# A change to a kernel

A Trainium2 kernel in Tile for eight cores. Each change is traced through the code before it is run; then its result is given, and at the end why.

## The inputs

From the reference program:

~~~python
D_MODEL = 1024
BATCH = 1
SEQ = 256
DEPTH = 2
BLOCK = 128
EPS = 1e-6
ROPE_BASE = 10000.0
MLA_HEADS = 8
MLA_NOPE = 64
MLA_ROPE = 32
MLA_V = 64
MLA_Q_RANK = 384
MLA_KV_RANK = 256
RET_HEADS = 8
RET_DK = 64
RET_DV = 128
SWA_HEADS = 16
SWA_KV_HEADS = 2
SWA_DIM = 64
WINDOW = 128
SB_HEADS = 8
SB_DIM = 64
D_FF = 3584
N_EXPERTS = 8
TOP_K = 2
MOE_BLOCK = 256
AB_SPLITS = (MLA_Q_RANK, MLA_KV_RANK, MLA_ROPE, RET_HEADS * RET_DK, RET_HEADS * RET_DK, RET_HEADS * RET_DV, RET_HEADS * RET_DV)
AB_IN = sum(AB_SPLITS)
AB_MIX = MLA_HEADS * MLA_V + RET_HEADS * RET_DV
CD_SPLITS = (SWA_HEADS * SWA_DIM, SWA_KV_HEADS * SWA_DIM, SWA_KV_HEADS * SWA_DIM, SB_HEADS * SB_DIM, SB_HEADS * SB_DIM, SB_HEADS * SB_DIM)
CD_IN = sum(CD_SPLITS)
CD_MIX = SWA_HEADS * SWA_DIM + SB_HEADS * SB_DIM
kernel_name = "hybrid_mla_retention_swa_stickbreak_moe"
_drawn_inputs = setup_float32
def setup_float32(seed: int = 0) -> dict:
    key = jax.random.key(0)
    ks = iter(jax.random.split(key, 32))
    NE = (DEPTH + 1) // 2
    NO = DEPTH // 2
    def w(shape, fan_in):
        return jax.random.normal(next(ks), shape, jnp.float32) * (fan_in ** -0.5)
    def gain(shape):
        return 1.0 + 0.02 * jax.random.normal(next(ks), shape, jnp.float32)
    return {
        'x': jax.random.normal(next(ks), (BATCH, SEQ, D_MODEL), jnp.float32),
        'ab_norm': gain((NE, D_MODEL)),
        'ab_w_in': w((NE, D_MODEL, AB_IN), D_MODEL),
        'mla_q_norm': gain((NE, MLA_Q_RANK)),
        'mla_w_uq': w((NE, MLA_Q_RANK, MLA_HEADS * (MLA_NOPE + MLA_ROPE)), MLA_Q_RANK),
        'mla_kv_norm': gain((NE, MLA_KV_RANK)),
        'mla_w_ukv': w((NE, MLA_KV_RANK, MLA_HEADS * (MLA_NOPE + MLA_V)), MLA_KV_RANK),
        'ret_gn': gain((NE, RET_HEADS * RET_DV)),
        'ab_w_out': w((NE, AB_MIX, D_MODEL), AB_MIX),
        'ffn_norm': gain((NE, D_MODEL)),
        'ffn_w_gate': w((NE, D_MODEL, D_FF), D_MODEL),
        'ffn_w_up': w((NE, D_MODEL, D_FF), D_MODEL),
        'ffn_w_down': w((NE, D_FF, D_MODEL), D_FF),
        'cd_norm': gain((NO, D_MODEL)),
        'cd_w_in': w((NO, D_MODEL, CD_IN), D_MODEL),
        'swa_sinks': 0.5 * jax.random.normal(next(ks), (NO, SWA_HEADS), jnp.float32),
        'cd_w_out': w((NO, CD_MIX, D_MODEL), CD_MIX),
        'moe_norm': gain((NO, D_MODEL)),
        'moe_router': w((NO, D_MODEL, N_EXPERTS), D_MODEL),
        'moe_w_gate': w((NO, N_EXPERTS, D_MODEL, D_FF), D_MODEL),
        'moe_w_up': w((NO, N_EXPERTS, D_MODEL, D_FF), D_MODEL),
        'moe_w_down': w((NO, N_EXPERTS, D_FF, D_MODEL), D_FF),
        'final_norm': gain((D_MODEL,)),
    }
def setup_float32(seed=0):
    import zlib
    import numpy as np
    out = dict(_drawn_inputs(seed))
    spreads = {}
    factors = {'mla_q_norm': 8.0,
     'mla_kv_norm': 3.275,
     'ret_gn': 3.955,
     'cd_norm': 3.147,
     'swa_sinks': 26.665,
     'final_norm': 7.989,
     'ffn_norm': 3.0,
     'moe_norm': 4.513}
    for name, (base, spread) in spreads.items():
        noise = np.random.default_rng([zlib.crc32(name.encode()), seed]).standard_normal(out[name].shape)
        drawn = base * np.exp(spread * noise) if base else spread * noise
        out[name] = __import__('jax').numpy.asarray(drawn.astype(out[name].dtype))
    for name, factor in factors.items():
        out[name] = (out[name] * factor).astype(out[name].dtype)
    return out
def setup_inputs():
    return {k: jnp.asarray(v).astype(jnp.bfloat16) for k, v in setup_float32(0).items()}
~~~

## The kernel

This version passes the check below. Parts that the changes do not touch are left out, as marked.

~~~python
import numpy as np
from concourse import mybir
import concourse.bass as bass
BF = mybir.dt.bfloat16
F16 = mybir.dt.float16
F32 = mybir.dt.float32
I32 = mybir.dt.int32
ALU = mybir.AluOpType
ACT = mybir.ActivationFunctionType
AX = mybir.AxisListType
ALL8 = ("core_a", "core_b", "hbm")
EPS = 1e-6
G8 = [list(range(8))]
NOSYNC = mybir.DependencyInfo(mybir.DependencyClass.NoSync, mybir.DependencyReason.DATA)
SYNC = mybir.DependencyInfo(mybir.DependencyClass.Sync, mybir.DependencyReason.DATA)
def input_shard_spec():
    col = (None, None, ALL8)
    return {
        "mla_w_uq": col,
        "mla_w_ukv": col,
        "ret_gn": (None, ALL8),
        "ffn_norm": (None, ALL8),
# ... lines 23 to 33 left out
def _tables():
    import ml_dtypes
    t = np.arange(256, dtype=np.float32)
    def cs(half):
        inv = (10000.0 ** (-np.arange(half, dtype=np.float32) / half)).astype(np.float32)
        a = t[None, :] * inv[:, None]
        return np.cos(a), np.sin(a)
# ... lines 41 to 68 left out
    D = np.zeros((8, 128, 512), np.float32)
# ... lines 70 to 81 left out
def kernel(tc, ins, outs, dbg=None):
    nc = tc.nc
    out = outs[0]
    V, S, T, P, Y = nc.vector, nc.scalar, nc.tensor, nc.gpsimd, nc.sync
# ... lines 86 to 91 left out
    def dump(name, ap):
        if dbg is not None:
            dbg(name, ap)
    from contextlib import ExitStack
    es = ExitStack()
    ET = mybir.EngineType
    es.enter_context(tc.manual_schedule(engines={ET.PE, ET.Activation, ET.DVE, ET.SP}))
    cp = es.enter_context(tc.sbuf_pool(name="cst", bufs=1))
    wp = es.enter_context(tc.sbuf_pool(name="wst", bufs=14))
    ap_ = es.enter_context(tc.sbuf_pool(name="acts", bufs=1))
    wk = es.enter_context(tc.sbuf_pool(name="work", bufs=2))
    pp = es.enter_context(tc.psum_pool(name="ps", bufs=8))
    def ps(shape, dt=F32, nm="ps"):
        return pp.tile(shape, dt, name=nm, tag="ps")
    def wt(shape, dt=BF, nm="w"):
        return wp.tile(shape, dt, name=nm, tag="w")
    NLE, SIL = "natural_log_exp_and_others", "silu_and_others"
    def warm(n_):
        w_ = ps([128, 512], nm="warm")
        for _ in range(n_):
            T.matmul(w_[:], zt[:, 0:128], zt[:], start=True, stop=True)
    def table(n_):
        S.preload_act_table_set(n_)
    zt = cp.tile([128, 512], BF, name="zt")
    V.memset(zt[:], 0.0)
    x_sb = ap_.tile([128, 2, 1024], BF, name="x_sb", tag="x")
    xin = ins["x"][0].rearrange("(j p) d -> p j d", p=128)
    for j in range(2):
        Y.dma_start(out=x_sb[:, j, :], in_=xin[:, j, :])
    B = cp.tile([128, 1024], BF, name="B")
# ... lines 122 to 124 left out
    Gab = ap_.tile([1, 1024], BF, name="Gab", tag="act")
    S.dma_start(out=Gab[:], in_=ins["ab_norm"][0:1, :])
    Gq = ap_.tile([1, 672], BF, name="Gq", tag="bqk")
    S.dma_start(out=Gq[:, 0:384], in_=ins["mla_q_norm"][0:1, :])
    S.dma_start(out=Gq[:, 384:640], in_=ins["mla_kv_norm"][0:1, :])
    Gown = cp.tile([1, 384], BF, name="Gown")
# ... lines 131 to 137 left out
    C = cp.tile([128, 384], F32, name="C")
# ... lines 139 to 144 left out
    wuq = cp.tile([84, 5, 96], BF, name="wuq")
    wukv = cp.tile([84, 4, 128], BF, name="wukv")
# ... lines 147 to 156 left out
    A = cp.tile([128, 1232], F16, name="A")
# ... lines 158 to 160 left out
    Dt = cp.tile([128, 2, 256], F16, name="Dt")
    PC = cp.tile([128, 20], F32, name="PC")
    gnb = cp.tile([128, 128], BF, name="gnb")
    xo = cp.tile([128, 2, 128], BF, name="xo")
    sink = cp.tile([128, 2], BF, name="sink")
    rtr = cp.tile([128, 8], BF, name="rtr")
    ones_bf = cp.tile([128, 1], BF, name="ones_bf")
    P.memset(ones_bf[:], 1.0)
    epst = cp.tile([128, 1], F32, name="epst")
    P.memset(epst[:], EPS)
    ones32 = cp.tile([128, 1], F32, name="ones32")
    P.memset(ones32[:], 1.0)
    zrow = zt[0:1, :]
    wfg = wt([128, 8, 448], nm="wfg")
    wfu = wt([128, 8, 448], nm="wfu")
# ... lines 176 to 180 left out
    jobs = []
    def job(dst, src_):
        jobs.append((dst, src_))
    job(wvg[:, :, 0:128], win[:, :, bass.ds(pid * 128 + 1696, 128)])
    job(wvg[:, :, 128:256], win[:, :, bass.ds(pid * 128 + 2720, 128)])
# ... lines 186 to 196 left out
    job(woA, ao[bass.ds(pid * 64, 64), :])
    for w_, n_ in ((wfg, "ffn_w_gate"), (wfu, "ffn_w_up")):
        s_ = ins[n_][0].rearrange("(k p) f -> p k f", p=128)
        for h_ in range(2):
            job(w_[:, 4 * h_:4 * h_ + 4, :], s_[:, 4 * h_:4 * h_ + 4, :])
    n_b = len(jobs)
    s_ = ins["ffn_w_down"][0].rearrange("(m p) f -> p m f", p=112)
# ... lines 204 to 219 left out
    for j in range(7):
        for lst, n_ in ((mg, "moe_w_gate"), (mu, "moe_w_up")):
            a = wt([128, 8, 512], nm=f"{n_}{j}")
            for h_ in range(2):
                e_, c_ = divmod(2 * j + h_, 7)
                job(a[:, :, 256 * h_:256 * h_ + 256], ins[n_][0, e_, :, 256 * c_:256 * c_ + 256].rearrange("(k p) f -> p k f", p=128))
            lst.append(a)
    wd = [ins["moe_w_down"][0, e_].rearrange("(m p) f -> p m f", p=128) for e_ in range(2)]
    def down_tile(nm, m0, cuts, f0, f1):
        a = wt([128, cuts[-1], f1 - f0], nm=nm)
        for a0, a1 in zip(cuts, cuts[1:]):
            e_, r_ = divmod(m0 + a0, 14)
            job(a[:, a0:a1, :], wd[e_][:, r_:r_ + a1 - a0, f0:f1])
        return a
    for j in range(6):
        md.append(down_tile(f"mda{j}", 5 * j, (0, 2, 3) if j == 5 else (0, 4, 5) if j == 2 else (0, 3, 5), 0, 768))
    mdb = [down_tile("mdb0", 0, (0, 8, 14, 16), 768, 1024), down_tile("mdb1", 16, (0, 8, 10, 12), 768, 1024)]
    cur = [0]
    gate = [None]
    mark = cp.tile([1, 16], F32, name="mark")
    mark_i = [0]
    def set_gate():
        m_ = P.memset(mark[:, mark_i[0]:mark_i[0] + 1], 0.0)
        mark_i[0] += 1
        tc.add_manual_dep(m_.ins, cc.last_trigger.ins.name, NOSYNC, reason="marks the trigger's issue")
        gate[0] = m_
    def issue(n, to=None):
        for _ in range(to - cur[0] if to is not None else n):
            if cur[0] >= len(jobs):
                return
            d_, s_ = jobs[cur[0]]
            cur[0] += 1
            ld = Y.dma_start(out=d_, in_=s_)
            if gate[0] is not None:
                tc.add_manual_dep(ld.ins, gate[0].ins.name, SYNC, reason="load after exchange")
    bA = ap_.tile([128, 8, 256], F16, name="bA")
    bB = ap_.tile([128, 8, 256], F16, name="bB")
    R1 = ap_.tile([128, 7168], BF, name="R1")
# ... lines 258 to 260 left out
    h3T = ap_.tile([128, 8, 32], F16, name="h3T")
    sA = [ap_.tile([128, 8, 2], F32, name=f"sA{i}") for i in range(2)]
    rA = ap_.tile([128, 8, 18], F32, name="rA")
# ... lines 264 to 269 left out
    sem_i = [0]
    def gather(dst, src):
        s = cc.sems[sem_i[0]]
        sem_i[0] += 1
        n = cc.remote_dma_broadcast_einops(dst[:], src, remote_sem=s, repeat="R p f -> S p R f")
        cc.wait_inc(s, n, acquire=[dst[:]])
    def a2a(dst, src):
        s = cc.sems[sem_i[0]]
        sem_i[0] += 1
        n = cc.remote_dma_broadcast_einops(dst[:], src, remote_sem=s, rearrange="R p S f -> S p R f")
        cc.wait_inc(s, n, acquire=[dst[:]])
    def pow_rs(dst, src, n, scale=None):
        S.activation(out=dst, in_=src, func=ACT.Ln, scale=1.0 / n if scale is None else scale, bias=epst[0:dst.shape[0], 0:1])
        S.activation(out=dst, in_=dst, func=ACT.Exp, scale=-0.5)
    warm(8)
    pgab = ps([128, 8], nm="pgab")
    for k in range(8):
        T.matmul(pgab[:, k:k + 1], Gab[0:1, 128 * k:128 * k + 128], ones_bf[0:1, :], start=True, stop=True)
    gab32 = cp.tile([128, 8], F32, name="gab32")
    V.tensor_copy(out=gab32[:], in_=pgab[:])
    xT = ap_.tile([128, 8, 256], F16, name="xT", tag="t2")
    ptx = [ps([128, 2, 256], BF, "ptx") for _ in range(4)]
    pl = ps([84, 256], nm="pl")
    def lat_mm(k):
        T.matmul(pl[:], wlat[:, k, :], xT[:, k, :], start=k == 0, stop=k == 7)
    for q in range(4):
# ... lines 296 to 298 left out
        for k in (2 * q, 2 * q + 1):
            if k % 2 == 0 or k == 1:
                V.tensor_scalar(out=xT[:, k, :], in0=ptx[q][:, k % 2, :], scalar1=gab32[:, k:k + 1], scalar2=None, op0=ALU.mult)
            else:
                S.activation(out=xT[:, k, :], in_=ptx[q][:, k % 2, :], func=ACT.Copy, scale=gab32[:, k:k + 1])
    for k in range(8):
        lat_mm(k)
    ssx = ap_.tile([128, 2], F32, name="ssx")
    junk = ap_.tile([128, 1024], BF, name="junk", tag="junk")
    for j in range(2):
        S.activation(out=junk[:], in_=x_sb[:, j, :], func=ACT.Square, accum_out=ssx[:, j:j + 1])
    Gf = ap_.tile([1, 1024], BF, name="Gf", tag="junk")
    jobs.insert(n_a, (Gf[:], ins["final_norm"][:].rearrange("(o f) -> o f", o=1)))
    r0 = ap_.tile([128, 2], F32, name="r0")
    pow_rs(r0[:], ssx[:], 1024)
    lmine = ap_.tile([84, 256], F16, name="lmine")
    p_ = V.tensor_copy(out=lmine[:], in_=pl[:])
    gather(lat, lmine[:])
    set_gate()
    issue(0, n_c + 4)
    dump("xT", xT)
# ... lines 320 to 328 left out
    wqs = ap_.tile([128, 8, 128], BF, name="wqs", tag="e5")
# ... lines 330 to 337 left out
    gq32 = cp.tile([84, 8], F32, name="gq32")
    V.tensor_copy(out=gq32[:], in_=pgq[:])
    WQ = ap_.tile([84, 5, 128], F16, name="WQ", tag="f1")
    WK = ap_.tile([84, 4, 128], F16, name="WK", tag="f2")
    WV = ap_.tile([84, 4, 64], F16, name="WV")
    P.memset(WK[:, 0:3, 64:128], 0.0)
    V.tensor_tensor(out=WQ[:, :, 0:96], in0=wuq[:], in1=gq32[:, 0:5].unsqueeze(2).broadcast_to([84, 5, 96]), op=ALU.mult)
    S.activation(out=WQ[:, :, 96:112], in_=WQ[:, :, 80:96], func=ACT.Copy)
    S.activation(out=WQ[:, :, 112:128], in_=WQ[:, :, 64:80], func=ACT.Copy)
    V.tensor_tensor(out=WK[:, :, 0:64], in0=wukv[:, :, 0:64], in1=gq32[:, 4:8].unsqueeze(2).broadcast_to([84, 4, 64]), op=ALU.mult)
    V.tensor_tensor(out=WV[:], in0=wukv[:, :, 64:128], in1=gq32[:, 4:8].unsqueeze(2).broadcast_to([84, 4, 64]), op=ALU.mult)
    P.tensor_copy(out=WK[:, 3, 64:128], in_=selm)
    r0q = ap_.tile([128, 2], F32, name="r0q")
    V.tensor_tensor(out=r0q[:], in0=r0[:], in1=r0[:], op=ALU.mult)
    r0n = ap_.tile([128, 2, 2], F32, name="r0n")
    V.tensor_scalar(out=r0n[:, :, 0], in0=r0q[:], scalar1=1.0 / 384, scalar2=None, op0=ALU.mult)
    V.tensor_scalar(out=r0n[:, :, 1], in0=r0q[:], scalar1=1.0 / 256, scalar2=None, op0=ALU.mult)
    r0m = ap_.tile([128, 2], F32, name="r0m")
    V.tensor_scalar(out=r0m[:], in0=r0[:], scalar1=-1.0, scalar2=None, op0=ALU.mult)
# ... lines 357 to 359 left out
    t1 = wk.tile([128, 256], F32, name="t1", tag="t1")
    t2 = wk.tile([128, 256], F32, name="t2", tag="t2")
    V.tensor_tensor(out=t1[:], in0=pqk[:, 0, :], in1=cosr, op=ALU.mult)
    sql = ap_.tile([84, 8, 256], BF, name="sql", tag="t1")
    S.activation(out=sql[:, 0:3, :], in_=lat[:, 0:3, :], func=ACT.Square)
    V.tensor_tensor(out=sql[:, 3:8, :], in0=lat[:, 3:8, :], in1=lat[:, 3:8, :], op=ALU.mult)
# ... lines 366 to 375 left out
    qT = ap_.tile([96, 256], F16, name="qT", tag="f8")
    kT = ap_.tile([96, 256], F16, name="kT", tag="f9")
    sc = float(96 ** -0.5)
    u1 = wk.tile([128, 256], F32, name="u1", tag="t1")
    u2 = wk.tile([128, 256], F32, name="u2", tag="t2")
    V.tensor_tensor(out=u1[64:128, :], in0=pQ[64:128, :], in1=csm[64:128, :], op=ALU.mult)
    msr = ap_.tile([128, 2, 2], F32, name="msr")
    V.tensor_tensor(out=msr[:], in0=pst[:], in1=r0n[:], op=ALU.mult)
    rqk = ap_.tile([128, 2, 2], F32, name="rqk")
    pow_rs(rqk[:], msr[:], 1)
    S.activation(out=qT[0:64, :], in_=pQ[0:64, :], func=ACT.Copy)
    csr = ap_.tile([128, 256], F32, name="csr", tag="e1")
    V.tensor_tensor(out=csr[64:128, :], in0=csm[64:128, :], in1=pb0[64:128, :], op=ALU.mult)
    V.tensor_tensor(out=rqk[:], in0=rqk[:], in1=r0[:].unsqueeze(2).broadcast_to([128, 2, 2]), op=ALU.mult)
    rkh = ap_.tile([128, 2], BF, name="rkh")
    rkl = ap_.tile([128, 2], BF, name="rkl")
    V.tensor_copy(out=rkh[:], in_=rqk[:, :, 1])
    V.tensor_tensor(out=rkl[:], in0=rqk[:, :, 1], in1=rkh[:], op=ALU.subtract)
# ... lines 394 to 397 left out
    V.tensor_tensor(out=u2[64:128, :], in0=pK[64:128, :], in1=csr[64:128, :], op=ALU.mult)
    kbs = ap_.tile([64, 256], F32, name="kbs", tag="e4")
    S.activation(out=kbs[:], in_=pbk[:], func=ACT.Copy)
    V.tensor_tensor(out=qT[64:96, :], in0=u1[64:96, :], in1=u1[96:128, :], op=ALU.add)
    V.tensor_tensor(out=kT[64:96, :], in0=u2[64:96, :], in1=u2[96:128, :], op=ALU.add)
    rqs = ap_.tile([128, 2], F32, name="rqs")
    V.tensor_tensor(out=kT[0:64, :], in0=pK[0:64, :], in1=kbs[:], op=ALU.mult)
    V.tensor_scalar(out=rqs[:], in0=rqk[:, :, 0], scalar1=sc, scalar2=None, op0=ALU.mult)
    V.tensor_tensor(out=t2[:], in0=pqk[:, 1, :], in1=sinr, op=ALU.mult)
    QT = ap_.tile([64, 256], F16, name="QT", tag="f5")
    KT = ap_.tile([64, 256], F16, name="KT", tag="f6")
    P.tensor_tensor(out=QT[:], in0=t1[0:64, :], in1=t2[0:64, :], op=ALU.add)
    P.tensor_tensor(out=KT[:], in0=t1[64:128, :], in1=t2[64:128, :], op=ALU.add)
    for k in range(8):
        T.matmul(pv[0][:], xT[:, k, 0:128], wvg[:, k, :], start=k == 0, stop=k == 7)
    pvm = ps([128, 2, 64], nm="pvm")
    Vm = ap_.tile([128, 2, 64], F16, name="Vm", tag="f10")
# ... lines 415 to 421 left out
    Vr = ap_.tile([128, 2, 128], F16, name="Vr", tag="f4")
    sg = ap_.tile([128, 2, 128], F32, name="sg", tag="e3")
    eg = ap_.tile([128, 2, 128], F32, name="eg", tag="e2")
# ... lines 425 to 429 left out
    gown32 = cp.tile([128, 3], F32, name="gown32")
    V.tensor_copy(out=gown32[:], in_=pgo[:, 0:3])
    gfin32 = cp.tile([128, 8], F32, name="gfin32")
    V.tensor_copy(out=gfin32[:], in_=pgo[:, 3:11])
# ... lines 434 to 443 left out
    mx = ap_.tile([128, 2], F32, name="mx")
    sm = ap_.tile([128, 2], F32, name="sm")
    p16 = [wk.tile([128, 256], F16, name="p16", tag="p16s") for _ in range(2)]
    S.activation(out=eg[:, 0, :], in_=pv[0][:, 128:256], func=ACT.Exp, scale=r0m[:, 0:1])
    S.activation(out=Vr[:, 0, :], in_=pv[0][:, 0:128], func=ACT.Copy, scale=r0q[:, 0:1])
    for j in range(2):
        n = 128 * (j + 1)
        V.tensor_reduce(out=mx[:, j:j + 1], in_=pS[j][:, 0:n], axis=AX.X, op=ALU.max, negate=True)
        V.tensor_tensor(out=mx[:, j:j + 1], in0=mx[:, j:j + 1], in1=rqs[:, j:j + 1], op=ALU.mult)
        S.activation(out=p16[j][:, 0:n], in_=pS[j][:, 0:n], func=ACT.Exp, bias=mx[:, j:j + 1], scale=rqs[:, j:j + 1], accum_out=sm[:, j:j + 1])
# ... lines 454 to 456 left out
    S.activation(out=Vr[:, 1, :], in_=pv[1][:, 0:128], func=ACT.Copy, scale=r0q[:, 1:2])
    P.tensor_scalar(out=eg[:], in0=eg[:], scalar1=1e30, scalar2=1.0, op0=ALU.min, op1=ALU.add)
    A0 = ap_.tile([128, 2, 256], F16, name="A0", tag="f3")
    PT = ap_.tile([128, 3, 128], F16, name="PT", tag="f11")
# ... lines 461 to 463 left out
        V.reciprocal(out=sm[:, j:j + 1], in_=sm[:, j:j + 1])
        V.tensor_scalar(out=p16[j][:, 0:n], in0=p16[j][:, 0:n], scalar1=sm[:, j:j + 1], scalar2=None, op0=ALU.mult)
# ... lines 466 to 469 left out
    V.tensor_copy(out=PT[:], in_=pPT[:])
    V.tensor_tensor(out=A0[:, 1, 128:256], in0=pa[:, 256:384], in1=Dt[:, 1, 128:256], op=ALU.mult)
# ... lines 472 to 479 left out
    st = wk.tile([128, 2, 6], F32, name="st", tag="st")
    mv = wk.tile([128, 2, 2], F32, name="mv", tag="mv")
    rs_ = wk.tile([128, 2], F32, name="rs_", tag="rs_")
    for j in range(2):
        V.bn_stats(out=st[:, j, :], in_=po[:, j, :])
    for j in range(2):
        V.bn_aggr(out=mv[:, j, :], in_=st[:, j, :])
# ... lines 487 to 489 left out
    mmla = ap_.tile([64, 256], F16, name="mmla", tag="f12")
    S.activation(out=mmla[:], in_=pO[:], func=ACT.Copy)
    hres = ap_.tile([128, 256], F32, name="hres")
    hrg = ap_.tile([128, 256], F32, name="hrg", tag="hrg")
# ... lines 494 to 496 left out
    po4 = []
    def out_parts(first, w_, mix, js=(0, 1)):
        for j in js:
            for q in range(2):
                if first:
                    po4.append(ps([128, 4, 128], nm="po4"))
                for d in range(4):
                    c0 = 128 * (4 * q + d)
                    T.matmul(po4[2 * j + q][:, d, :], w_[:, c0:c0 + 128], mix[:, 128 * j:128 * j + 128],
                             start=first and d == 0, stop=not first, skip_group_check=True)
    out_parts(True, woA, mmla[:])
    dump("mmla", mmla)
    mret = ap_.tile([128, 256], F16, name="mret", tag="f7")
    for j in range(2):
        V.scalar_tensor_tensor(out=sg[:, j, :], in0=pv[j][:, 128:256], scalar=r0[:, j:j + 1], in1=eg[:, j, :], op0=ALU.mult, op1=ALU.mult)
        V.tensor_tensor(out=sg[:, j, :], in0=sg[:, j, :], in1=gnb[:], op=ALU.mult)
    for j in range(2):
        yn = wk.tile([128, 128], F32, name="yn", tag="yn")
        V.tensor_scalar(out=yn[:], in0=po[:, j, :], scalar1=mv[:, j, 0:1], scalar2=rs_[:, j:j + 1], op0=ALU.subtract, op1=ALU.mult)
        y16 = wk.tile([128, 128], F16, name="y16", tag="y16")
        V.tensor_tensor(out=y16[:], in0=yn[:], in1=sg[:, j, :], op=ALU.mult)
        T.transpose(pt[:, 128 * j:128 * j + 128], y16[:], id16)
    V.tensor_copy(out=mret[:], in_=pt[:])
    dump("mret", mret)
    def reduce_parts(parts):
        sd = ap_.tile([128, 8, 256], F16, name="sd", tag="x")
        for j in range(2):
            sl_ = slice(128 * j, 128 * j + 128)
            V.tensor_copy(out=sd[:, 0:4, sl_], in_=parts[2 * j][:])
            e_ = S.activation(out=sd[:, 4:8, sl_], in_=parts[2 * j + 1][:], func=ACT.Copy)
            a2a(bB[:, :, sl_], sd[:, :, sl_])
    def sum_parts(idx, between=None):
        pr = ps([128, 256], nm="pr")
        hg = wk.tile([128, 256], F16, name="hg", tag="hg")
        for j in range(2):
            sl_ = slice(128 * j, 128 * j + 128)
            for r in range(8):
                T.matmul(pr[:, sl_], id16, bB[:, r, sl_], start=r == 0, stop=r == 7)
            if idx is not None:
                p_ = V.scalar_tensor_tensor(out=hg[:, sl_], in0=pr[:, sl_], scalar=gown32[:, idx:idx + 1], in1=hrg[:, sl_], op0=ALU.mult, op1=ALU.add)
                gather(bA[:, :, sl_], hg[:, sl_])
            V.tensor_tensor(out=hres[:, sl_], in0=hres[:, sl_], in1=pr[:, sl_], op=ALU.add)
        if idx is not None:
            sums(idx, hres[:], between)
            if idx == 0:
                V.tensor_scalar(out=hrg[:], in0=hres[:], scalar1=gown32[:, 1:2], scalar2=None, op0=ALU.mult)
    def sums(idx, src, between=None):
        sq = wk.tile([128, 256], BF, name="sq", tag="sqh")
        S.activation(out=sq[:], in_=src, func=ACT.Square)
        if between is not None:
            between()
        p_ = ps([128, 2], nm="pss")
        for j in range(2):
            T.matmul(p_[:, j:j + 1], sq[:, 128 * j:128 * j + 128], ones_bf[:], start=True, stop=True)
        s_ = wk.tile([128, 2], F32, name="s_", tag="s_")
        e_ = V.tensor_copy(out=s_[:], in_=p_[:])
        gather(sA[idx], s_[:])
        set_gate()
    def get_r(idx, sdst):
        r = ap_.tile([128, 2], F32, name=f"r{idx}")
        V.tensor_reduce(out=r[:], in_=sdst[:].rearrange("p r j -> p j r"), axis=AX.X, op=ALU.add)
        pow_rs(r[:], r[:], 1024)
        return r
    def bcast(cols):
        hi = wk.tile([128, 2], BF, name="bhi", tag="bhi")
        lo_ = wk.tile([128, 2], BF, name="blo", tag="blo")
        V.tensor_copy(out=hi[:], in_=cols[:])
        V.tensor_tensor(out=lo_[:], in0=cols[:], in1=hi[:], op=ALU.subtract)
        p_ = ps([128, 256], nm="pbc")
        for j in range(2):
            T.matmul(p_[:, 128 * j:128 * j + 128], hi[:, j:j + 1].broadcast_to([128, 128]), idb, start=True, stop=False)
            T.matmul(p_[:, 128 * j:128 * j + 128], lo_[:, j:j + 1].broadcast_to([128, 128]), idb, start=False, stop=True)
        o = ap_.tile([128, 256], F32, name="rb", tag="rb")
        S.activation(out=o[:], in_=p_[:], func=ACT.Copy)
        return o
    V.tensor_copy(out=hres[:], in_=px[:])
    V.tensor_scalar(out=hrg[:], in0=hres[:], scalar1=gown32[:, 0:1], scalar2=None, op0=ALU.mult)
    out_parts(False, woB, mret[:])
    reduce_parts(po4)
    set_gate()
    issue(2)
    warm(5)
    sum_parts(0)
    issue(13)
    dump("h1", hres)
    warm(8)
    act = ap_.tile([112, 4, 256], F16, name="act", tag="act")
    pgs = []
    def ffn_mm(m):
        two = []
        for w_ in (wfg, wfu):
            pg = ps([112, 256], nm="pg")
            for k in range(8):
                T.matmul(pg[:], w_[:, k, 112 * m:112 * m + 112], hA[0][:, k, :], start=k == 0, stop=k == 7)
            two.append(pg)
        pgs.append(two)
# ... lines 593 to 596 left out
    for m in range(4):
# ... lines 598 to 600 left out
        gu = wk.tile([128, 2, 256], F32, name="gu", tag="gu")
        sl = wk.tile([128, 256], F32, name="sl", tag="t1")
        V.tensor_tensor(out=gu[0:112, 0, :], in0=pg[:], in1=rb[0:112, :], op=ALU.mult)
        S.activation(out=sl[0:112], in_=gu[0:112, 0, :], func=ACT.Silu)
        V.tensor_tensor(out=gu[0:112, 1, :], in0=pu[:], in1=rb[0:112, :], op=ALU.mult)
        V.tensor_tensor(out=act[:, m, :], in0=sl[0:112], in1=gu[0:112, 1, :], op=ALU.mult)
    table(NLE)
    pd4 = []
    for j in range(2):
        for q in range(2):
            p_ = ps([128, 4, 128], nm="pd")
            for d in range(4):
                for m in range(4):
                    T.matmul(p_[:, d, :], wfd[:, m, 128 * (4 * q + d):128 * (4 * q + d) + 128], act[:, m, 128 * j:128 * j + 128], start=m == 0, stop=m == 3)
            pd4.append(p_)
    reduce_parts(pd4)
    sink32 = cp.tile([128, 2], F32, name="sink32")
    V.tensor_copy(out=sink32[:], in_=sink[:])
    rtr32 = cp.tile([128, 8], F32, name="rtr32")
    V.tensor_copy(out=rtr32[:], in_=rtr[:])
    rtrg = cp.tile([128, 8], F32, name="rtrg")
    V.tensor_scalar(out=rtrg[:], in0=rtr32[:], scalar1=gown32[:, 2:3], scalar2=None, op0=ALU.mult)
    sl32 = ap_.tile([128, 2, 128], F32, name="sl32", tag="e3")
    slh = ap_.tile([128, 2, 128], F16, name="slh", tag="f9")
    sll = ap_.tile([128, 2, 128], F16, name="sll", tag="f10")
    for hh in range(2):
        V.tensor_scalar(out=sl32[:, hh, :], in0=id32, scalar1=PC[:, hh:hh + 1], scalar2=None, op0=ALU.mult)
    V.tensor_copy(out=slh[:], in_=sl32[:])
    V.tensor_tensor(out=sll[:], in0=sl32[:], in1=slh[:], op=ALU.subtract)
    warm(3)
    h2 = hA[1]
    P.tensor_copy(out=wc[:, :, 320:384], in_=wc[:, :, 256:320])
    pj = [ps([128, 256], nm="pj") for _ in range(2)]
    pbq = ps([64, 2, 256], nm="pbq")
    pvc = ps([128, 2, 128], nm="pvc")
    def proj(dst, c0, c1, j):
        for k in range(8):
            T.matmul(dst, wc[:, k, c0:c1], h2[:, k, 128 * j:128 * j + 128], start=k == 0, stop=k == 7)
    def proj_rest(j, sq_done=False):
        sl_ = slice(128 * j, 128 * j + 128)
        if not sq_done:
            proj(pj[0][:, sl_], 0, 128, j)
        proj(pj[1][:, sl_], 256, 384, j)
        for k in range(8):
            T.matmul(pvc[:, j, :], h2[:, k, sl_], wc[:, k, 384:512], start=k == 0, stop=k == 7)
    sum_parts(1, lambda: proj(pj[0][:, 0:128], 0, 128, 0))
    issue(10)
    dump("h2", hres)
    proj_rest(0, True)
    for a in range(2):
        proj(pbq[:, a, 0:128], 128 + 64 * a, 192 + 64 * a, 0)
    r2 = get_r(2, sA[1])
    rb = bcast(r2)
    for a in range(2):
        proj(pbq[:, a, 128:256], 128 + 64 * a, 192 + 64 * a, 1)
    proj_rest(1)
    bqk = ap_.tile([64, 2, 256], F16, name="bqk", tag="bqk")
    sqT = ap_.tile([128, 256], F16, name="sqT", tag="f8")
    skT = ap_.tile([128, 256], F16, name="skT", tag="f4")
    Vc = ap_.tile([128, 2, 128], F16, name="Vc", tag="f7")
    V.scalar_tensor_tensor(out=bqk[:, 0, :], in0=pbq[:, 0, :], scalar=0.125, in1=rb[0:64, :], op0=ALU.mult, op1=ALU.mult)
    V.tensor_tensor(out=bqk[:, 1, :], in0=pbq[:, 1, :], in1=rb[0:64, :], op=ALU.mult)
    V.scalar_tensor_tensor(out=sqT[:], in0=pj[0][:], scalar=0.125, in1=rb[:], op0=ALU.mult, op1=ALU.mult)
    V.tensor_tensor(out=skT[:], in0=pj[1][:], in1=rb[:], op=ALU.mult)
    for j in range(2):
        S.activation(out=Vc[:, j, :], in_=pvc[:, j, :], func=ACT.Copy, scale=r2[:, j:j + 1])
    def sb_scores(p_, last):
        T.matmul(p_[:, 0:256], bqk[:, 1, 0:128], bqk[:, 0, :], start=True, stop=False, skip_group_check=True)
        T.matmul(p_[:, 256:384], bqk[:, 1, 128:256], bqk[:, 0, 128:256], start=False, stop=False, skip_group_check=True)
        T.matmul(p_[:, 0:128], idb, strictT, start=False, stop=last, skip_group_check=True)
        T.matmul(p_[:, 256:384], idb, strictT, start=False, stop=last, skip_group_check=True)
    pz = ps([128, 384], nm="pz")
    sb_scores(pz, True)
    ab = ap_.tile([128, 384], F32, name="ab", tag="e1")
    sp = ap_.tile([128, 384], F32, name="sp", tag="e2")
# ... lines 676 to 685 left out
    sb_scores(pcm, False)
    warm(2)
    mx3 = ap_.tile([128, 2, 3], F32, name="mx3")
    nm_ = ap_.tile([128, 2, 2], F32, name="nm_")
    den = ap_.tile([128, 2, 2], F32, name="den")
    es_ = ap_.tile([128, 2, 2], F32, name="es_")
    pw16 = [wk.tile([128, 384], F16, name="pw16", tag="pw16") for _ in range(2)]
    def swa_max(hh):
        V.tensor_reduce(out=mx3[:, hh, :], in_=pSw[hh][:].rearrange("p (a b) -> p a b", a=3), axis=AX.X, op=ALU.max)
        V.tensor_tensor(out=mx3[:, hh, 1:2], in0=mx3[:, hh, 1:2], in1=mx3[:, hh, 2:3], op=ALU.max)
        V.tensor_scalar(out=nm_[:, hh, :], in0=mx3[:, hh, 0:2], scalar1=sink32[:, hh:hh + 1], scalar2=-1.0, op0=ALU.max, op1=ALU.mult)
    def swa_exp(hh):
        S.activation(out=pw16[hh][:, 0:128], in_=pSw[hh][:, 0:128], func=ACT.Exp, bias=nm_[:, hh, 0:1], accum_out=den[:, hh, 0:1])
        S.activation(out=pw16[hh][:, 128:384], in_=pSw[hh][:, 128:384], func=ACT.Exp, bias=nm_[:, hh, 1:2], accum_out=den[:, hh, 1:2])
        S.activation(out=es_[:, hh, :], in_=nm_[:, hh, :], func=ACT.Exp, bias=sink32[:, hh:hh + 1])
    def swa_norm(hh):
        V.tensor_tensor(out=den[:, hh, :], in0=den[:, hh, :], in1=es_[:, hh, :], op=ALU.add)
        V.reciprocal(out=den[:, hh, :], in_=den[:, hh, :])
        V.tensor_scalar(out=pw16[hh][:, 0:128], in0=pw16[hh][:, 0:128], scalar1=den[:, hh, 0:1], scalar2=None, op0=ALU.mult)
        V.tensor_scalar(out=pw16[hh][:, 128:384], in0=pw16[hh][:, 128:384], scalar1=den[:, hh, 1:2], scalar2=None, op0=ALU.mult)
# ... lines 706 to 709 left out
    swa_exp(0)
    V.scalar_tensor_tensor(out=sp[:], in0=pz[:], scalar=0.0, in1=ab[:], op0=ALU.max, op1=ALU.add)
    swa_max(1)
    T.matmul(pcm[:, 0:256], uneg, sp[:, 0:256], start=False, stop=False, skip_group_check=True)
# ... lines 714 to 716 left out
    aT = ap_.tile([128, 384], F16, name="aT", tag="f2")
# ... lines 718 to 721 left out
    PT2 = [wk.tile([128, 384], F16, name="PT2", tag="PT2") for _ in range(2)]
# ... lines 723 to 727 left out
    T.matmul(pO[:, 128:256], Vc[:, 1, 64:128], aT[:, 256:384], start=False, stop=True)
    warm(3)
    for b in range(3):
        T.transpose(pPTw[1][:, 128 * b:128 * b + 128], pw16[1][:, 128 * b:128 * b + 128], id16)
    V.tensor_copy(out=PT2[1][:], in_=pPTw[1][:])
    msb = ap_.tile([64, 256], F16, name="msb", tag="f5")
    mswa = ap_.tile([128, 256], F16, name="mswa", tag="f6")
    pO2 = ps([128, 256], nm="pOw")
    def swa_pv(hh):
        hs = slice(64 * hh, 64 * hh + 64)
        T.matmul(pO2[hs, :], Vc[:, 0, 0:64], PT2[hh][:, 0:256], start=True, stop=False, skip_group_check=True)
        T.matmul(pO2[hs, 128:256], Vc[:, 1, 0:64], PT2[hh][:, 256:384], start=False, stop=True, skip_group_check=True)
# ... lines 740 to 742 left out
    out_parts(True, woD, msb[:], (0,))
    swa_pv(1)
    V.tensor_copy(out=mswa[:], in_=pO2[:])
    out_parts(True, woD, msb[:], (1,))
    dump("msb", msb)
    dump("mswa", mswa)
    out_parts(False, woC, mswa[:])
    reduce_parts(po4)
    set_gate()
    issue(2)
    warm(4)
    sum_parts(None)
    dump("h3", hres)
    plg = ps([128, 2, 8], nm="plg")
    for j in range(2):
        T.matmul(plg[:, j, :], hres[:, 128 * j:128 * j + 128], rtrg[:], start=True, stop=True)
    warm(2)
    sq = wk.tile([128, 256], F32, name="sq3", tag="t2")
    S.activation(out=sq[:], in_=hres[:], func=ACT.Square)
    hg = wk.tile([128, 256], F16, name="hg3", tag="hg")
    V.tensor_scalar(out=hg[:], in0=hres[:], scalar1=gown32[:, 2:3], scalar2=None, op0=ALU.mult)
    lgm = ap_.tile([128, 18], F32, name="lgm")
    V.tensor_copy(out=lgm[:, 0:16], in_=plg[:].rearrange("p a b -> p (a b)"))
    pls = ps([128, 2], nm="pls")
    for j in range(2):
        T.matmul(pls[:, j:j + 1], sq[:, 128 * j:128 * j + 128], ones32[:], start=True, stop=True)
    ptk = ps([128, 256], F16, "ptk")
    for j in range(2):
        T.transpose(ptk[:, 128 * j:128 * j + 128], hg[:, 128 * j:128 * j + 128], id16)
    V.tensor_copy(out=lgm[:, 16:18], in_=pls[:])
    gather(rA, lgm[:])
    htok = ap_.tile([128, 256], F16, name="htok", tag="f11")
    V.tensor_copy(out=htok[:], in_=ptk[:])
    gather(bA, htok[:])
    h16 = ap_.tile([128, 256], F16, name="h16", tag="f12")
    S.activation(out=h16[:], in_=hres[:], func=ACT.Copy)
    set_gate()
    issue(100)
    a2a(h3T, h16[:].rearrange("p (s t) -> p s t", s=8))
    pgx = [ps([128, 2, 256], nm=f"pgx{i}") for i in range(2)]
    pSc = ps([128, 2, 2, 256], BF, "pSc")
    pgs_ = ps([128, 8], nm="pgs_")
    pgu = [ps([128, 2, 256], nm=f"pgu{i}") for i in range(4)]
    for t_ in (*pgu, *pgx):
        T.matmul(t_[:], zt[:, 0:128], zt[:], start=True, stop=True)
    lg = ap_.tile([128, 18], F32, name="lg")
    V.tensor_reduce(out=lg[:], in_=rA[:].rearrange("p r f -> p f r"), axis=AX.X, op=ALU.add)
    lgv = lg[:, 0:16].rearrange("p (a b) -> p a b", a=2)
    m8 = wk.tile([128, 2, 8], F32, name="m8", tag="m8")
    own = wk.tile([128, 2, 2, 8], F32, name="own", tag="own")
    lo = wk.tile([128, 2, 2], F32, name="lo", tag="lo")
    sel = ap_.tile([128, 2, 2], BF, name="sel")
    r3 = ap_.tile([128, 2], F32, name="r3")
    pow_rs(r3[:], lg[:, 16:18], 1024)
    V.tensor_tensor(out=own[:], in0=lgv.unsqueeze(1).broadcast_to([128, 2, 2, 8]),
                    in1=PC[:, 4:20].rearrange("p (e x) -> p e x", e=2).unsqueeze(2).broadcast_to([128, 2, 2, 8]), op=ALU.mult)
    V.tensor_reduce(out=lo[:], in_=own[:], axis=AX.X, op=ALU.add)
    for j in range(2):
        V.max(out=m8[:, j, :], in_=lgv[:, j, :])
    V.tensor_tensor(out=sel[:], in0=lo[:], in1=m8[:, :, 1].unsqueeze(1).broadcast_to([128, 2, 2]), op=ALU.is_ge)
    ppos = pgx[0][:, 0, 0:6]
    T.matmul(ppos[:, 0:4], usel, sel[:].rearrange("p e j -> p (e j)"), start=True, stop=True)
    T.matmul(ppos[:, 0:4].rearrange("p (e j) -> p e j", e=2)[:, :, 1], onesb, sel[:, :, 0], start=False, stop=True, skip_group_check=True)
    T.matmul(ppos[:, 4:6], onesb, sel[:, :, 0], start=False, stop=False, skip_group_check=True)
    T.matmul(ppos[:, 4:6], onesb, sel[:, :, 1], start=False, stop=True, skip_group_check=True)
    warm(2)
    sel32 = ap_.tile([128, 2, 2], F32, name="sel32")
    V.tensor_copy(out=sel32[:], in_=sel[:])
    cnt = ap_.tile([1, 4], I32, name="cnt")
    pos = ap_.tile([128, 6], F32, name="pos")
    V.tensor_copy(out=pos[:], in_=ppos)
    V.tensor_scalar(out=cnt[:, 0:2], in0=ppos[0:1, 4:6], scalar1=1.0, scalar2=None, op0=ALU.max)
    Pm = ap_.tile([128, 2, 2, 256], BF, name="Pm", tag="e5")
    Pr = ap_.tile([128, 2, 2, 256], BF, name="Pr", tag="junk")
    selr = ap_.tile([128, 2, 2], F32, name="selr")
    V.tensor_tensor(out=selr[:], in0=sel32[:], in1=r3[:].unsqueeze(1).broadcast_to([128, 2, 2]), op=ALU.mult)
    def onehot(dst, val, e_, js=(0, 1)):
        for j in js:
            V.tensor_scalar(out=dst[:, e_, j, :], in0=iota, scalar1=pos[:, 2 * e_ + j:2 * e_ + j + 1], scalar2=val[:, e_, j:j + 1], op0=ALU.is_equal, op1=ALU.mult)
    onehot(Pr, selr, 0)
    gt = ap_.tile([128, 2, 2], F32, name="gt")
    e1 = wk.tile([128, 2, 2], F32, name="e1", tag="e1")
    e2 = wk.tile([128, 2], F32, name="e2", tag="e2")
    def over_e(a_):
        return a_.unsqueeze(1).broadcast_to([128, 2, 2])
# ... lines 828 to 832 left out
    big = wk.tile([1, 2], F32, name="big", tag="big")
    P.tensor_scalar(out=big[:], in0=pos[0:1, 4:6], scalar1=128.5, scalar2=None, op0=ALU.is_ge)
    P.tensor_tensor(out=big[:, 0:1], in0=big[:, 0:1], in1=big[:, 1:2], op=ALU.add)
    P.tensor_scalar(out=big[:, 1:2], in0=big[:, 0:1], scalar1=0.5, scalar2=255.0, op0=ALU.is_ge, op1=ALU.mult)
    P.tensor_scalar(out=cnt[:, 2:3], in0=big[:, 1:2], scalar1=1.0, scalar2=None, op0=ALU.add)
    cregA = S.value_load(cnt[0:1, 0:1], min_val=1, max_val=256)
    srC = S.shape_register(1)
    S.move_shape([srC], shapes=[[(1, cregA)]])
    sr = [None, None]
    def count_reg(e_):
        nreg = T.value_load(cnt[0:1, e_:e_ + 1], min_val=1, max_val=256)
        sr[e_] = T.shape_register(e_)
        T.move_shape([sr[e_]], shapes=[[(1, nreg)]])
    count_reg(0)
    xg = [ap_.tile([128, 8, 256], BF, name=f"xg{e_}", tag=("t1", "xg1")[e_]) for e_ in range(2)]
    def gather_tokens(e_, k2, t_):
        for a in range(2):
            k = 2 * k2 + a
            for j in range(2):
                T.matmul(t_[:, a, :].shape_from_register(sr[e_]), hT[:, k, j, :], Pr[:, e_, j, :].shape_from_register(sr[e_]), start=j == 0, stop=j == 1)
        if e_ == 0 and k2 != 1:
            for a in range(2):
                S.activation(out=xg[0][:, 2 * k2 + a, :].shape_from_register(srC), in_=t_[:, a, :].shape_from_register(srC), func=ACT.Copy)
        elif k2 % 2:
            V.tensor_copy(out=xg[e_][:, 2 * k2:2 * k2 + 2, :], in_=t_[:])
        else:
            S.activation(out=xg[e_][:, 2 * k2:2 * k2 + 2, :], in_=t_[:], func=ACT.Copy)
    for k2, t_ in enumerate(pgu):
        gather_tokens(0, k2, t_)
    warm(3)
    S.activation(out=e1[:], in_=e1[:], func=ACT.Exp)
    S.activation(out=e2[:], in_=e2[:], func=ACT.Exp)
    table(SIL)
    onehot(Pr, selr, 1)
    V.tensor_scalar(out=e2[:], in0=e2[:], scalar1=1.0, scalar2=None, op0=ALU.add)
    V.reciprocal(out=e2[:], in_=e2[:])
    V.tensor_tensor(out=gt[:], in0=e1[:], in1=over_e(e2[:]), op=ALU.mult)
    V.tensor_tensor(out=gt[:], in0=gt[:], in1=sel32[:], op=ALU.mult)
    gthl = ap_.tile([128, 2, 2, 2], BF, name="gthl")
    V.tensor_copy(out=gthl[:, :, :, 0], in_=gt[:])
    V.tensor_tensor(out=gthl[:, :, :, 1], in0=gt[:], in1=gthl[:, :, :, 0], op=ALU.subtract)
    Sc = ap_.tile([128, 2, 2, 256], BF, name="Sc", tag="f3")
    gsl = ap_.tile([128, 2, 2], F32, name="gsl")
    ysl = [ap_.tile([128, 2, 1024], F16, name="ysl", tag="x")[:], bA[:].rearrange("p (a b) t -> p a (b t)", a=2)]
    P.memset(ysl[0][:, 1], 0.0)
    for m in range(28):
        e_ = m // 14
        pg = pgu[m % 4]
        for a, w_ in enumerate((mg, mu)):
            for k in range(8):
                T.matmul(pg[:, a, :].shape_from_register(sr[e_]), w_[m // 4][:, k, 128 * (m % 4):128 * (m % 4) + 128],
                         xg[e_][:, k, :].shape_from_register(sr[e_]), start=k == 0, stop=k == 7)
        if m == 20:
            for i_ in range(2):
                for st in range(2):
                    for j in range(2):
                        T.transpose(pSc[:, i_, st, 128 * j:128 * j + 128], Pm[:, i_, j, 128 * st:128 * st + 128], idb)
        if m == 22:
            for i_ in range(2):
                for st in range(2):
                    for j in range(2):
                        T.matmul(pgs_[:, 4 * i_ + 2 * st:4 * i_ + 2 * st + 2], Pm[:, i_, j, 128 * st:128 * st + 128], gthl[:, i_, j, :], start=j == 0, stop=j == 1)
        if m == 3:
            count_reg(1)
# ... lines 897 to 902 left out
        sl = wk.tile([128, 256], F32, name="slm", tag="t2")
        S.activation(out=sl[:], in_=pg[:, 0, :], func=ACT.Silu)
        V.tensor_tensor(out=actm[:, m, :], in0=sl[:], in1=pg[:, 1, :], op=ALU.mult)
        if m in (4, 6, 8, 10):
            gather_tokens(1, m // 2 - 2, pgx[m // 2 % 2])
        if m == 12:
            P.memset(ysl[1][:, 1], 0.0)
        if m in (23, 24):
            S.activation(out=Sc[:, m - 23], in_=pSc[:, m - 23], func=ACT.Copy)
        if m == 25:
            V.tensor_reduce(out=gsl[:].rearrange("p e s -> p (e s)"), in_=pgs_[:, 0:8].rearrange("p (a b) -> p a b", a=4), axis=AX.X, op=ALU.add)
    table(NLE)
    sdh_ = ap_.tile([128, 2048], F16, name="sdh", tag="t2")
    sdh = [sdh_[:, 0:1536].rearrange("p (s k t) -> p s k t", s=8, k=6), sdh_[:, 1536:2048].rearrange("p (s k t) -> p s k t", s=8, k=2)]
    py = [[ps([128, 2, 256], nm="py") for _ in range(3)] for _ in range(2)]
    pyb = [ps([128, 2, 256], nm="pyb") for _ in range(2)]
    pyt = [ps([128, 768], F16, "pyt") for _ in range(2)]
    wrm = ps([128, 512], nm="warm")
    pso_ = [ps([128, 2, 256], nm="pso") for _ in range(2)]
    pr = ps([128, 256], nm="pr2")
    y16b = [ap_.tile([128, 2, 256], F16, name=f"y16b{e_}", tag=("f1", "f2")[e_]) for e_ in range(2)]
    def evac_b(e_):
        V.tensor_copy(out=y16b[e_][:, 0, :], in_=pyb[e_][:, 0, :])
        S.activation(out=y16b[e_][:, 1, :], in_=pyb[e_][:, 1, :], func=ACT.Copy)
    def slots_out_b(e_):
        for st in range(2):
            for k in range(2):
                T.transpose(pyt[st][:, 128 * k:128 * k + 128], y16b[e_][:, k, 128 * st:128 * st + 128], id16)
        V.tensor_scalar(out=ysl[e_][:, 0, 768:1024], in0=pyt[0][:, 0:256], scalar1=gsl[:, e_, 0:1], scalar2=None, op0=ALU.mult)
        S.activation(out=ysl[e_][:, 1, 768:1024], in_=pyt[1][:, 0:256], func=ACT.Copy, scale=gsl[:, e_, 1:2])
    y16 = [ap_.tile([128, 6, 256], F16, name=f"y16m{e_}", tag=("t1", "xg1")[e_]) for e_ in range(2)]
    def scatter(dst, k):
        for e_ in range(2):
            T.matmul(dst, ysl[e_][:, 0, 128 * k:128 * k + 128], Sc[:, e_, 0, :], start=e_ == 0, stop=False, skip_group_check=True)
        for e_ in range(2):
            T.matmul(dst.shape_from_register(sr3), ysl[e_][:, 1, 128 * k:128 * k + 128], Sc[:, e_, 1, :].shape_from_register(sr3), start=False, stop=e_ == 1, skip_group_check=True)
    def slots_out(e_):
        for st in range(2):
            for k in range(6):
                T.transpose(pyt[st][:, 128 * k:128 * k + 128], y16[e_][:, k, 128 * st:128 * st + 128], id16)
        V.tensor_scalar(out=ysl[e_][:, 0, 0:768], in0=pyt[0][:], scalar1=gsl[:, e_, 0:1], scalar2=None, op0=ALU.mult)
        S.activation(out=ysl[e_][:, 1, 0:768], in_=pyt[1][:], func=ACT.Copy, scale=gsl[:, e_, 1:2])
    for e_ in range(2):
        for t_ in py[e_]:
            T.matmul(t_[:], zt[:, 0:128], zt[:], start=True, stop=False, skip_group_check=True)
        for m in range(14 * e_, 14 * e_ + 14):
            for k in range(6):
# ... lines 950 to 953 left out
        V.tensor_copy(out=y16[e_][:, 0:2, :], in_=py[e_][0][:])
        S.activation(out=y16[e_][:, 2:4, :], in_=py[e_][1][:], func=ACT.Copy)
        V.tensor_copy(out=y16[e_][:, 4, :], in_=py[e_][2][:, 0, :])
        S.activation(out=y16[e_][:, 5, :], in_=py[e_][2][:, 1, :], func=ACT.Copy)
    for m in range(28):
        e_ = m // 14
        w_ = mdb[m // 16][:, m % 16, :]
        if m % 14 == 0:
            T.matmul(pyb[e_][:], zt[:, 0:128], zt[:], start=True, stop=False, skip_group_check=True)
        for k in range(2):
            T.matmul(pyb[e_][:, k, :].shape_from_register(sr[e_]), w_[:, 128 * k:128 * k + 128], actm[:, m, :].shape_from_register(sr[e_]),
                     start=False, stop=m % 14 == 13, skip_group_check=True)
        if m == 13:
# ... lines 967 to 971 left out
        if m == 15:
            for h_ in range(3):
                pso = pso_[h_ % 2]
                for a in range(2):
                    scatter(pso[:, a, :], 2 * h_ + a)
                dst = sdh[0][:, :, 2 * h_:2 * h_ + 2, :]
                src_ = pso[:].rearrange("p k (s t) -> p s k t", s=8)
                if h_ == 1:
                    S.activation(out=dst, in_=src_, func=ACT.Copy)
                else:
                    V.tensor_copy(out=dst, in_=src_)
            a2a(rcm[0], sdh[0].rearrange("p s k t -> p s (k t)"))
    T.matmul(pr[:], id16, h3T[:].rearrange("p k t -> p (k t)"), start=True, stop=False, skip_group_check=True)
    evac_b(1)
    slots_out_b(1)
    sqf = wk.tile([128, 256], BF, name="sqf", tag="sqh")
    og = ap_.tile([128, 2, 4, 32], F16, name="og")
    def og_part(b0, b1):
        V.tensor_tensor(out=og[:, :, b0:b1, :].rearrange("p a b t -> p b a t"), in0=pr[:, 64 * b0:64 * b1].rearrange("p (b a t) -> p b a t", a=2, t=32),
                        in1=gfin32[:, 2 * b0:2 * b1].rearrange("p (b a) -> p b a", a=2).unsqueeze(3).broadcast_to([128, b1 - b0, 2, 32]), op=ALU.mult)
    for a in range(2):
        pso = ps([128, 256], nm="pso")
        scatter(pso[:], 6 + a)
        dst = sdh[1][:, :, a, :]
        src_ = pso[:].rearrange("p (s t) -> p s t", s=8)
        if a:
            S.activation(out=dst, in_=src_, func=ACT.Copy)
        else:
            V.tensor_copy(out=dst, in_=src_)
    a2a(rcm[1], sdh[1].rearrange("p s k t -> p s (k t)"))
    for r in range(8):
        T.matmul(pr[:, 0:192], id16, rcm[0][:, r, :], start=False, stop=r == 7, skip_group_check=True)
    S.activation(out=sqf[:, 0:192], in_=pr[:, 0:192], func=ACT.Square)
    og_part(0, 3)
    pss = ps([128, 1], nm="pssf")
    for r in range(8):
        T.matmul(pr[:, 192:256], id16, rcm[1][:, r, :], start=False, stop=r == 7, skip_group_check=True)
    S.activation(out=sqf[:, 192:256], in_=pr[:, 192:256], func=ACT.Square)
    og_part(3, 4)
    for b in range(4):
        for k in range(8):
            T.matmul(pss[32 * b:32 * b + 32, :], sqf[:, 32 * k:32 * k + 32], ones_bf[:], start=k == 0, stop=k == 7, tile_position=(0, 32 * b))
    r4 = ap_.tile([128, 1], F32, name="r4")
# ... lines 1015 to 1018 left out
    ob = ap_.tile([128, 256], BF, name="ob")
    V.tensor_scalar(out=ob[:], in0=pto[:].rearrange("p k f -> p (k f)"), scalar1=r4[:, 0:1], scalar2=None, op0=ALU.mult)
    for h_ in range(4):
        gather(fin[32 * h_:32 * h_ + 32], ob[32 * h_:32 * h_ + 32])
    for b in range(4):
        eng = Y if b % 2 == 0 else S
        eng.dma_start(out=out[0].rearrange("(r t) (b f) -> b t r f", t=32, b=4)[b], in_=fin[32 * b:32 * b + 32])
    es.close()
~~~

## The check

Each version is built for the chip and then run in the instruction-level simulator with its race detector on. The run must end, and the outputs must be finite and agree with the reference within bounds. A version can fail by a data race, a semaphore race, a deadlock, NaN or inf, wrong values, a read of memory that it has not written, or a refusal by the build. The simulator fills memory that was never written with NaN and refuses most reads of bytes that still belong to an earlier tile. Tile gives a tile its slot at its first write; tiles of one tag take their slots in the order in which the code first writes them, while other ready work may be reordered; a deadlock over slots is found when the kernel is built.

## Change 1, to the kernel above

~~~diff
--- before.py
+++ after.py
@@ -577,9 +577,9 @@
     issue(2)
     warm(5)
     sum_parts(0)
-    issue(13)
+    issue(12)
     dump("h1", hres)
-    warm(8)
+    warm(2)
     act = ap_.tile([112, 4, 256], F16, name="act", tag="act")
     pgs = []
     def ffn_mm(m):
@@ -614,6 +614,8 @@
                     T.matmul(p_[:, d, :], wfd[:, m, 128 * (4 * q + d):128 * (4 * q + d) + 128], act[:, m, 128 * j:128 * j + 128], start=m == 0, stop=m == 3)
             pd4.append(p_)
     reduce_parts(pd4)
+    set_gate()
+    issue(1)
     sink32 = cp.tile([128, 2], F32, name="sink32")
     V.tensor_copy(out=sink32[:], in_=sink[:])
     rtr32 = cp.tile([128, 8], F32, name="rtr32")
@@ -644,7 +646,7 @@
         for k in range(8):
             T.matmul(pvc[:, j, :], h2[:, k, sl_], wc[:, k, 384:512], start=k == 0, stop=k == 7)
     sum_parts(1, lambda: proj(pj[0][:, 0:128], 0, 128, 0))
-    issue(10)
+    issue(9)
     dump("h2", hres)
     proj_rest(0, True)
     for a in range(2):
@@ -749,7 +751,7 @@
     out_parts(False, woC, mswa[:])
     reduce_parts(po4)
     set_gate()
-    issue(2)
+    issue(3)
     warm(4)
     sum_parts(None)
     dump("h3", hres)
@@ -783,8 +785,7 @@
     pSc = ps([128, 2, 2, 256], BF, "pSc")
     pgs_ = ps([128, 8], nm="pgs_")
     pgu = [ps([128, 2, 256], nm=f"pgu{i}") for i in range(4)]
-    for t_ in (*pgu, *pgx):
-        T.matmul(t_[:], zt[:, 0:128], zt[:], start=True, stop=True)
+    warm(4)
     lg = ap_.tile([128, 18], F32, name="lg")
     V.tensor_reduce(out=lg[:], in_=rA[:].rearrange("p r f -> p f r"), axis=AX.X, op=ALU.add)
     lgv = lg[:, 0:16].rearrange("p (a b) -> p a b", a=2)
~~~

### Trace

1. The hunks in order.
 - `issue(13)` becomes `issue(12)`, and `warm(8)` becomes `warm(2)`. These touch Sync loads and one "ps" scratch tile.
 - After `reduce_parts(pd4)`, `set_gate()` and `issue(1)` are added: one `mark` column, one Pool memset, one load.
 - `issue(10)` becomes `issue(9)`.
 - `issue(2)` after the second `reduce_parts(po4)` becomes `issue(3)`.
 - The loop `for t_ in (*pgu, *pgx): T.matmul(t_[:], zt[:, 0:128], zt[:], start=True, stop=True)` is replaced by `warm(4)`. Six PSUM tiles of [128, 2, 256] F32 lose a full write (2 × 256 × 4 = 2048 bytes per partition, one bank each), and one scratch tile gains four writes.

2. Load counts. Let c be the cursor after `issue(0, n_c + 4)`. In the old code it reads c+2, c+15, c+25, c+27, then the rest. In the new code it reads c+2, c+14, c+15, c+24, c+27, then the rest. Job order is unchanged. Only job c+14 (the thirteenth of the old 13) and job c+24 (the tenth of the old 10) move later.

3. Is a moved load now written after a reader of its tile? Job c+14 now stands after the `pd4` matmuls, so it would matter if it filled `wfg`, `wfu` or `wfd`. It still precedes `P.tensor_copy(out=wc[:, :, 320:384], ...)`, the first printed read of `wc`. Job c+24 now stands after `woC` and `woD` are read by `out_parts`. `n_c` and part of the job list are left out, so which tiles these jobs fill is not printed. Both gate and up loads of `wfg` and `wfu` lie before `n_b`, and the MoE weights come at the end of the list. This point stays open and carries no weight.

4. The new gate. `set_gate` writes `mark[:, mark_i[0]:mark_i[0] + 1]`. The printed calls are: after `gather(lat, ...)`, after the first `reduce_parts(po4)`, in `sums(0)`, the new one, in `sums(1)`, after the second `reduce_parts(po4)`, and before `issue(100)`. That is seven columns, and `mark` has 16. The memset targets SBUF on Pool, which is legal.

5. Could the new gate form a cycle? The memset depends on `cc.last_trigger`, here the second `a2a` of `reduce_parts(pd4)`, whose data are `sd`, written from `pd4`. None of those reads the load issued after the gate, provided that load is not one of the weights already consumed (step 3). Load c+14 waits for the memset, and the memset waits for a trigger that stands earlier in the code. No back edge is seen.

6. Warm counts. `warm(2)` writes one "ps" tile twice from `zt`, which is memset at the start, and nothing reads the result. Each matmul has `start=True`. This is harmless.

7. PSUM slots around the last hunk. The tag has 8 buffers and slots are taken at first write. Old first writes: the six tiles at the loop, then a warm tile, another warm tile, `pSc` at m == 20 and `pgs_` at m == 22. New first writes: warm, `pgx[0]` through `ppos`, warm, `pgu[0..3]`, warm, `pgx[1]` at m == 6, `pSc`, `pgs_`. Together `pgx`, `pgu`, `pSc` and `pgs_` make 8 tiles, and each warm tile has no reader and is finished after its matmuls. At the third warm, `pgx[0]` and four `pgu` are live: five, plus one. No slot waits on a tile that needs it, so no deadlock appears here.

8. Does `ppos` depend on the removed write? `ppos` is `pgx[0][:, 0, 0:6]`. Its first matmul, on columns 0:4, has `start=True`. Then `T.matmul(ppos[:, 4:6], onesb, sel[:, :, 0], start=False, ...)` writes columns 4:6. The Trainium skill (PSUM) states that a first matmul clears the written bits over the whole 2 KiB bank and the quadrants written, so 4:6 are overwritten and then accumulated. All six columns are written before `V.tensor_copy(out=pos[:], in_=ppos)`. This closes without the removed loop.

9. Who now writes `pgu` before its first read? The only remaining writer before the reads is `gather_tokens`: `T.matmul(t_[:, a, :].shape_from_register(sr[e_]), hT[:, k, j, :], Pr[:, e_, j, :].shape_from_register(sr[e_]), ...)`. The register comes from `cnt`, the maximum of 1 and the number of tokens routed to local expert 0. Each matmul writes columns 0..n-1 of each 256-column half. With 256 tokens and two of 8 experts each, the mean n is 512 / 8 = 64; n = 256 would need every token to choose this expert.

10. The readers, trip by trip, with n = 64 as the illustration.
 - k2 = 0, `pgu[0]`: `e_ == 0 and k2 != 1` holds, so Scalar copies `t_[:, a, :].shape_from_register(srC)`, with `srC` from the same `cnt[0:1, 0:1]`. It reads columns 0..63, just those written.
 - k2 = 1, `pgu[1]`: the first branch is skipped, `k2 % 2` is 1, and `V.tensor_copy(out=xg[e_][:, 2 * k2:2 * k2 + 2, :], in_=t_[:])` reads all 2 × 256 columns. Columns 64..255 of each half have no writer in this tile.
 - k2 = 2 and 3 use the register form again.

11. Could another write fill columns n..255 of `pgu[1]` first? `warm(4)`, `warm(2)` and `warm(3)` each make their own tile through `ps([128, 512], nm="warm")`, not `pgu`. Even where a warm tile held the same bank earlier, its bytes belong to that tile. Nothing else printed between `pgu`'s creation and the copy writes it. In the unchanged code the removed loop wrote `t_[:]` for all six tiles, which is what made the full read legal. The later `py` and `pyb` tiles keep such a full `zt` write before their register-shaped matmuls.

12. Further exposed reads. `S.activation(out=sl[:], in_=pg[:, 0, :], func=ACT.Silu)` and `in1=pg[:, 1, :]` read full halves of `pgu[m % 4]` from m = 0, again written only to the register count. `gather_tokens(1, ...)` copies `pgx[0]` and `pgx[1]` with full `t_[:]` at m = 4, 6, 8, 10. All come after the copy in step 10. The values past n would be dropped by the register-shaped consumers, but the read itself takes place.

13. Weighing. The load moves balance, the gate has room, and the warm changes close. The removed loop was the only full write of `pgu` and `pgx`, and the first whole-tile read with a register-sized write is the Vector copy at k2 = 1. The bank was held by earlier "ps" tiles, so its tail bytes are unwritten by this tile. That is met on every schedule whenever n is below 256, ahead of any numerical effect. The forecast is a refused read of PSUM bytes that `pgu[1]` never wrote.

Verdict before the run: it reads memory that it has not written, or goes out of bounds (chance of passing: 4 in 100).

### Result

The version read memory that it had not written, or went out of bounds.

~~~text
concourse.bass_interp.WorkerFailure: Worker process crashed during simulation: 1 (exit code 1), 2 (exit code 1), 3 (exit code 1), 5 (exit code 1), 6 (exit code 1), 8 (exit code 1)
Worker 1 raised RuntimeError: Attempt to read data for psum tensor pgu1_1241 (id: 81) accessed memory that's potentially conflicting with
- warm_1040 (line 105, id: 60)
- pPT2_1079 (line 105, id: 62)
~~~

## Trying a fix

Steps 9 to 11 found it: pgu1_1241 (id 81) is `pgu[1]`, copied whole at k2 = 1. Its unwritten columns still belong to warm_1040 (id 60) and pPT2_1079 (id 62). Restoring the full writes also covers step 12's reads of `pgu` and `pgx`.

~~~diff
--- before.py
+++ after.py
@@ -786,5 +786,6 @@
     pgs_ = ps([128, 8], nm="pgs_")
     pgu = [ps([128, 2, 256], nm=f"pgu{i}") for i in range(4)]
-    warm(4)
+    for t_ in (*pgu, *pgx):
+        T.matmul(t_[:], zt[:, 0:128], zt[:], start=True, stop=True)
     lg = ap_.tile([128, 18], F32, name="lg")
     V.tensor_reduce(out=lg[:], in_=rA[:].rearrange("p r f -> p f r"), axis=AX.X, op=ALU.add)
~~~

Six matmuls again write all 512 columns of `pgu[0..3]` and `pgx[0..1]` before any register-sized write, so every full read is covered. With one warm tile or `pSc` and `pgs_`, the tag needs at most 8 slots, as in the passing version. The moved loads and the seventh `mark` column stay. The failing run reached the expert stage past the earlier consumers, which weighs against a late load; a race or a wrong value there remains the small risk. Chance of passing: 94 in 100.

The patched version passed the check.

The run confirms that full writes of `pgu` and `pgx` ahead of the register-sized ones cure the read; the patched version was not run on a chip. The patch gives up the hunk's `warm(4)` on a scratch tile. The moved loads, the added gate and `warm(2)` stay and passed together, none tested alone. No other printed place needs mending.

## Why change 1 failed

The deciding rule, stated with the check, is that most reads of bytes that still belong to an earlier tile are refused. Before the change the removed loop protected these lines by writing all 512 columns of each tile.

On a chip likely only the checker objects: the printed consumers of the tail, the gate/up and `pyb` matmuls, are cut to the same register, so stale columns are dropped. The `py` matmuls are left out; not run.

The trace in hindsight. The forecast was right. Steps 9 to 11 decided it, and they hold: register-sized writer, full-width copy at k2 = 1, and `warm` making its own tile. `pgu[0]` is first read at register size, so step 10 rightly placed the fault one tile later.

Recounted: the load cursors, seven executions of `set_gate()` from six printed call sites (the one in `sums` runs twice), 2048 bytes per tile, eight PSUM slots.

Steps 3 and 5 rested on left-out jobs. The patched version keeps every changed `issue` count and the new gate and passes, so neither a late load nor a cycle through the gate appears in it; which tiles those jobs fill is still not printed. Step 12's further exposed reads are covered in the patched version by the same full writes.

To carry over. When a change removes dummy matmuls that look like warm-up, check whether their destinations are tiles later written only in part, as through `shape_from_register`, and read beyond that part; if so, those matmuls may have been the only writer of the rest.
